# A change to a kernel

A Trainium2 kernel in raw Bass for eight cores. Each change is traced through the code before it is run; then its result is given, and at the end why.

## The inputs

From the reference program:

~~~python
D_MODEL = 2048
BATCH = 8
SEQ = 2048
DEPTH = 2
GATE_WIDTH = D_MODEL
SB_WIDTH = D_MODEL // 2
SB_HEAD_DIM = 128
SB_HEADS = SB_WIDTH // SB_HEAD_DIM
SB_BLOCK = 128
POOL_WIDTH = D_MODEL - SB_WIDTH
POOL_WINDOWS = (2, 4, 8, 16)
POOL_GROUPS = len(POOL_WINDOWS)
POOL_GROUP_DIM = POOL_WIDTH // POOL_GROUPS
EVEN_IN = 3 * SB_WIDTH + POOL_WIDTH + GATE_WIDTH
SCONV_WIDTH = D_MODEL // 2
SCONV_K = 3
CONF_WIDTH = D_MODEL - SCONV_WIDTH
CONF_K = 31
ODD_IN = 3 * SCONV_WIDTH + 2 * CONF_WIDTH + GATE_WIDTH
N_EVEN = (DEPTH + 1) // 2
N_ODD = DEPTH // 2
EPS = 1e-6
kernel_name = "hybrid_stickbreak_pool_shortconv_conformer"
def setup_inputs(seed: int = 0) -> dict:
    key = jax.random.key(seed)
    ks = jax.random.split(key, 20)
    f32 = jnp.float32
    nrm = lambda k, shape, s: jax.random.normal(k, shape, f32) * s
    return {
        "x": jax.random.normal(ks[0], (BATCH, SEQ, D_MODEL), f32),
        "ln_pre_even": 1.0 + nrm(ks[1], (N_EVEN, D_MODEL), 0.05),
        "w_in_even": nrm(ks[2], (N_EVEN, D_MODEL, EVEN_IN), D_MODEL ** -0.5),
        "pool_w": nrm(ks[3], (N_EVEN, POOL_GROUPS, POOL_GROUP_DIM, POOL_GROUP_DIM), POOL_GROUP_DIM ** -0.5),
        "pool_scale": 1.0 + nrm(ks[4], (N_EVEN, POOL_WIDTH), 0.1),
        "w_out_even": nrm(ks[5], (N_EVEN, D_MODEL, D_MODEL), D_MODEL ** -0.5),
        "ln_post_even": 1.0 + nrm(ks[6], (N_EVEN, D_MODEL), 0.05),
        "ln_pre_odd": 1.0 + nrm(ks[7], (N_ODD, D_MODEL), 0.05),
        "w_in_odd": nrm(ks[8], (N_ODD, D_MODEL, ODD_IN), D_MODEL ** -0.5),
        "sconv_w": nrm(ks[9], (N_ODD, SCONV_K, SCONV_WIDTH), SCONV_K ** -0.5),
        "dconv_w": nrm(ks[10], (N_ODD, CONF_K, CONF_WIDTH), CONF_K ** -0.5),
        "dconv_b": nrm(ks[11], (N_ODD, CONF_WIDTH), 0.02),
        "cnorm_g": 1.0 + nrm(ks[12], (N_ODD, CONF_WIDTH), 0.05),
        "cnorm_b": nrm(ks[13], (N_ODD, CONF_WIDTH), 0.02),
        "w_out_odd": nrm(ks[14], (N_ODD, D_MODEL, D_MODEL), D_MODEL ** -0.5),
        "ln_post_odd": 1.0 + nrm(ks[15], (N_ODD, D_MODEL), 0.05),
    }
~~~

## The kernel

This version passes the check below. Parts that the changes do not touch are left out, as marked.

~~~python
import numpy as np
from contextlib import ExitStack
import concourse.bass as bass
import concourse.mybir as mybir
from concourse.bass_utils import run_bass_kernel_spmd
F32 = mybir.dt.float32
BF16 = mybir.dt.bfloat16
F32R = mybir.dt.float32r
AF = mybir.ActivationFunctionType
ALU = mybir.AluOpType
S = 2048
D = 2048
EPS = 1e-6
QSCALE = float(1.0 / np.sqrt(128.0))
POOL_WINDOWS = (2, 4, 8, 16)
NEG = -1.0e30
class Tok:
    __slots__ = ("sem", "sid", "val")
    def __init__(self, sem, sid, val):
        self.sem, self.sid, self.val = sem, sid, val
class Chan:
    __slots__ = ("sem", "sid", "cnt")
    def __init__(self, sem, sid):
        self.sem, self.sid, self.cnt = sem, sid, 0
class Buf:
    __slots__ = ("w", "r", "old", "kids")
    def __init__(self, old=()):
        self.w = None
        self.r = {}
        self.old = list(old)
        self.kids = []
    def sub(self):
        b = Buf([self])
        self.kids.append(b)
        return b
class Eng:
    def __init__(self, h, sem, sid):
        self.h, self.sem, self.sid = h, sem, sid
        self.n = 0
        self.seen = {}
    def wait(self, tok):
        if tok is None:
            return
        if self.seen.get(tok.sid, 0) >= tok.val:
            return
        self.seen[tok.sid] = tok.val
        self.h.wait_ge(tok.sem, tok.val)
class K:
# ... lines 49 to 55 left out
        self.sp = self._eng("sp", nc.sync)
# ... lines 57 to 59 left out
    def new_sem(self, name):
        sem = self.st.enter_context(self.nc.semaphore(name))
        self._sid += 1
        return sem, self._sid
    def _eng(self, name, h):
        sem, sid = self.new_sem("s_" + name)
        return Eng(h, sem, sid)
    def chan(self):
        return Chan(*self.new_sem("d%d" % (self._sid + 1)))
    def place(self, name, shape, dt, off, nbytes):
        t = self.nc.alloc_sbuf_tensor_at(name, shape, dt, offset=off)
        lo, hi = off, off + nbytes
        b = Buf([o for l, h, o in self.places if l < hi and lo < h])
        self.places.append((lo, hi, b))
        return t, b
    def _old(self, eng, b):
        for o in b.old:
            if o.w is None and o.old:
                self._old(eng, o)
            for x in [o] + o.kids:
                eng.wait(x.w)
                for t in x.r.values():
                    eng.wait(t)
    def _deps(self, eng, reads, writes):
        for b in reads:
            eng.wait(b.w)
        for b in writes:
            if b.w is None:
                self._old(eng, b)
            eng.wait(b.w)
            for t in b.r.values():
                eng.wait(t)
    def _reg(self, tok, reads, writes):
        for b in reads:
            b.r[tok.sid] = tok
        for b in writes:
            b.w = tok
            b.r = {}
    def op(self, eng, fns, reads=(), writes=()):
        self._deps(eng, reads, writes)
        if not isinstance(fns, (list, tuple)):
            fns = [fns]
        ins = None
        for fn in fns:
            ins = fn()
        eng.n += 1
        ins.then_inc(eng.sem, 1)
        tok = Tok(eng.sem, eng.sid, eng.n)
        self._reg(tok, reads, writes)
        return tok
    def dma(self, eng, pairs, chan, reads=(), writes=()):
        self._deps(eng, reads, writes)
        if chan.cnt:
            eng.wait(Tok(chan.sem, chan.sid, chan.cnt))
        for out, in_ in pairs:
            chan.cnt += 16
            eng.h.dma_start(out=out, in_=in_).then_inc(chan.sem, 16)
        tok = Tok(chan.sem, chan.sid, chan.cnt)
        self.dma_last[chan.sid] = tok
        self._reg(tok, reads, writes)
        return tok
    def fence(self):
        toks = [Tok(e.sem, e.sid, e.n) for e in self.engs if e.n > 0] + list(self.dma_last.values())
        for e in self.engs:
            for t in toks:
                e.wait(t)
def build(layers=(0, 1)):
    nc = bass.Bass("TRN2", target_bir_lowering=False)
    def din(name, shape, dt=F32):
        return nc.dram_tensor(name, shape, dt, kind="ExternalInput").ap()
    x_in = din("x", [S, D])
    out_d = nc.dram_tensor("out", [S, D], F32, kind="ExternalOutput").ap()
    x1_d = nc.dram_tensor("x1s", [S, D], F32, kind="Internal").ap()
# ... lines 133 to 137 left out
    w1c = din("w1c", [8, 16, 128, 256])
    w1g = din("w1g", [8, 16, 128, 128])
    w1s = din("w1s", [8, 16, 128, 512])
    w1o = din("w1o", [4, 16, 128, 512])
# ... lines 142 to 145 left out
    with ExitStack() as st:
        k = K(nc, st)
        pe, act, dve, pool, sp = k.pe, k.act, k.dve, k.pool, k.sp
        T, A, V, G = nc.tensor, nc.scalar, nc.vector, nc.gpsimd
        MUL, ADD, SUB = ALU.mult, ALU.add, ALU.subtract
        BASE = 16512
        pos = {"c": BASE}
        def const(name, cols, dt, size):
            t = nc.alloc_sbuf_tensor_at(name, [128, cols], dt, offset=pos["c"])
            pos["c"] += (cols * size + 31) // 32 * 32
            return t
# ... lines 157 to 160 left out
        bones = const("bones", 128, F32, 4)
# ... lines 162 to 165 left out
        AB = R1o + 65536
        assert AB + 79200 <= 229344, AB
        cb_, fmb, epsb = Buf(), Buf(), Buf()
        R0 = nc.alloc_sbuf_tensor_at("R0", [128, 16, 2048], BF16, offset=R0o)
        R1 = nc.alloc_sbuf_tensor_at("R1", [128, 16, 2048], BF16, offset=R1o)
        Rc = nc.alloc_sbuf_tensor_at("Rc", [128, 32, 512], F32, offset=R0o)
        Ry = nc.alloc_sbuf_tensor_at("Ry", [128, 16, 2048], BF16, offset=R0o)
        banks = [st.enter_context(nc.psum_tensor("ps%d" % i, [128, 512], F32))[:, :] for i in range(8)]
        bankb = [Buf() for _ in range(8)]
        uid = {"n": 0}
        def place(name, shape, dt, off):
            size = 2 if dt == BF16 else 4
            n = size
            for s_ in shape[1:]:
                n *= s_
            uid["n"] += 1
            assert off + n <= 79200, (name, off + n)
            return k.place("%s_%d" % (name, uid["n"]), shape, dt, AB + off, n)
        psc = fm[:, 0:8]
        def swv(c, kk):
            return fm[:, 8 + c * 3 + kk: 9 + c * 3 + kk]
        def dbv(g):
            return fm[:, 32 + g:33 + g]
        def cgv(g):
            return fm[:, 64 + g:65 + g]
        def cbv(g):
            return fm[:, 96 + g:97 + g]
        invc = fm[:, 128:192]
        chs = k.chan()
        cst, cstb = place("cst", [128, 416], F32, 77024)
        k.dma(sp, [(cst[:], cst_d)], chs, writes=[cstb])
        k.dma(sp, [(fm[:], fm_d)], k.chan(), writes=[fmb])
        k.op(dve, lambda: V.tensor_copy(out=identb[:], in_=cst[:, 0:128]), reads=[cstb], writes=[cb_])
        k.op(dve, lambda: V.tensor_copy(out=negm[:], in_=cst[:, 128:256]), reads=[cstb], writes=[cb_])
        k.op(dve, lambda: V.tensor_copy(out=bones[:].bitcast(F32R), in_=cst[:, 256:384]), reads=[cstb], writes=[cb_])
        k.op(dve, lambda: V.tensor_copy(out=id32[:], in_=cst[:, 384:416]), reads=[cstb], writes=[cb_])
        k.op(dve, lambda: V.memset(epsc[:], EPS), writes=[epsb])
        onesR = bones[:].bitcast(F32R)
        nb = {"n": 0}
        def next_bank(lo, hi):
            b = lo + nb["n"] % (hi - lo)
            nb["n"] += 1
            return b
        def wview(src):
            return src.rearrange("dc p c -> p dc c")
        def proj(b, w, wb, c0, rhs, rb, lo, n=512):
            fns = [lambda dc=dc: T.matmul(banks[b][:, 0:n], lhsT=w[:, dc, c0:c0 + 128], rhs=rhs[:, dc, lo:lo + n],
                                          start=(dc == 0), stop=(dc == 15)) for dc in range(16)]
            k.op(pe, fns, reads=[wb] + rb, writes=[bankb[b]])
        def rstd_of(ss, dst, b):
            k.op(act, lambda: A.activation(out=dst, in_=ss, func=AF.Sqrt, scale=1.0 / D, bias=epsc[:, 0:1]),
                 reads=[b, epsb], writes=[b])
            k.op(dve, lambda: V.reciprocal(out=dst, in_=dst), reads=[b], writes=[b])
        def tr_evac(xn, xnb, dst, i, dstb, b0, b1):
            for hf, (bk, eng) in enumerate(((b0, act), (b1, dve))):
                pv = banks[bk].bitcast(BF16)
# ... lines 222 to 233 left out
        h1b = [[Buf(), Buf()] for _ in range(16)]
        def tgb(hb, tg):
            return [x for i in range(tg * 4, tg * 4 + 4) for x in hb[i]]
        yb = [[Buf() for _ in range(4)] for _ in range(16)]
        def y0(c, lo, hi):
            return R1[:, c, lo:hi]
        wgs = [place("wg", [128, 16, 512], BF16, 16384 * j) for j in range(2)]
# ... lines 241 to 245 left out
        gch = k.chan()
        def gate_load(b, t, tb, ch, pieces=1, after=None):
            if pieces == 1:
                k.dma(pool, [(t[:, :, 0:512], wview(w0g[b]))], ch, writes=[tb])
        def gate_unit(b, t, tb, cc, tg, bk):
            c = b * 4 + cc
            proj(bk, t, tb, cc * 128, R0, tgb(h0b, tg), tg * 512)
            k.op(act, lambda: A.activation(out=y0(c, tg * 512, (tg + 1) * 512), in_=banks[bk], func=AF.Silu),
                 reads=[bankb[bk]], writes=[yb[c][tg]])
# ... lines 255 to 257 left out
        def st_load(n):
            i = 15 - n
            t, tb = xt[n % 3]
            k.dma(sp, [(t[:], x_in[i * 128:(i + 1) * 128, :])], xc[n % 3], writes=[tb])
            if n == 0:
                k.dma(sp, [(gpre[:], gb_d[0])], gch, writes=[gpreb])
# ... lines 264 to 276 left out
        for p_ in range(4):
            pool.wait(xt[min(p_, 2)][1].w)
            k.dma(pool, [(wg0[:, p_ * 4:p_ * 4 + 4, :], w0g[0][p_ * 4:p_ * 4 + 4].rearrange("dc p c -> p dc c"))],
                  wpc[p_], writes=[wpb[p_]])
# ... lines 281 to 311 left out
        def wh_load(h):
            k.dma(pool, [(wh[h % 2][0][:], wview(w0h[h]))], whc[h % 2], writes=[wh[h % 2][1]])
# ... lines 314 to 337 left out
        def pj_bank():
            b = 6 + pj["n"] % 2
            pj["n"] += 1
            return b
        def pe_raw(fns, reads, writes):
            k._deps(pe, reads, writes)
            for fn in fns:
                fn()
        def head_units(h):
            P = h % 2
# ... lines 348 to 425 left out
        def s_t(s):
            n, bt = s["n"], 3 + s["id"] % 2
            a, ab = At[s["id"] % 4]
            at, atb = ATt[s["id"] % 4]
            fns = [lambda q=q: T.matmul(banks[bt][:, q * 128:(q + 1) * 128], lhsT=a[:, q * 128:(q + 1) * 128],
                                        rhs=identb[:], start=True, stop=True) for q in range(n // 128)]
            k.op(pe, fns, reads=[ab, cb_], writes=[bankb[bt]])
            k.op(act, lambda: A.activation(out=at[:, 0:n], in_=banks[bt][:, 0:n], func=AF.Copy),
                 reads=[bankb[bt]], writes=[atb])
# ... lines 435 to 458 left out
                    def g3_unit(cc, tg):
                        gate_unit(3, g3["t"], g3["b"], cc, tg, pj_bank())
# ... lines 461 to 490 left out
        U = [[place("U", [128, 528], F32, 2112 * (2 * c + j)) for j in range(2)] for c in range(4)]
# ... lines 492 to 496 left out
        wob = [None] * 4
# ... lines 498 to 544 left out
        for pas in range(2):
# ... lines 546 to 551 left out
            for tg in (3, 2, 1, 0):
                for gi in (2 * pas, 2 * pas + 1):
# ... lines 554 to 558 left out
                    if len(pend) > 1:
                        pool_lin(*pend.pop(0))
                if pas == 1 and tg > 0:
                    b = 4 - tg
                    wob[b] = [Buf(tgb(h0b, tg))]
                    k.dma(pool, [(R0[:, :, tg * 512:(tg + 1) * 512], wview(w0o[b]))], woch[b], writes=wob[b])
        pool_lin(*pend.pop(0))
        def wo0(dg, fc):
            if dg == 0:
                return blk0[fc // 8][0][:, fc % 8, :]
            tg = 4 - dg
            return R0[:, fc, tg * 512:(tg + 1) * 512]
        def out_phase(xin, xinb, ysrc, ybufs, wo, wob, gp, gpb, xrs, xrc, tmps, nbk, dst_d, dstb, stc, nxt=None):
            pend_n = []
            for n in range(16):
                i = 15 - n
                tg = i // 4
                xr, xrb = xrs[n % len(xrs)]
                k.dma(sp, [(xr[:], xin[i * 128:(i + 1) * 128, :])], xrc[n % len(xrs)],
                      reads=([xinb[i]] if xinb is not None else []), writes=[xrb])
                sb4 = Buf()
                s4 = stat[:, 32 + 4 * (n % 4):36 + 4 * (n % 4)]
                bks = []
                for dg in range(4):
                    bk = next_bank(0, nbk)
                    bks.append(bk)
                    fns = [lambda fc=fc: T.matmul(banks[bk], lhsT=ysrc(fc, i * 128, (i + 1) * 128), rhs=wo(dg, fc),
                                                  start=(fc == 0), stop=(fc == 15)) for fc in range(16)]
                    k.op(pe, fns, reads=ybufs(tg) + wob[dg], writes=[bankb[bk]])
                    tmp, tmpb = tmps[dg % 2]
                    k.op(act, lambda: A.activation(out=tmp[:], in_=banks[bk], func=AF.Square,
                                                   accum_out=s4[:, dg:dg + 1]),
                         reads=[bankb[bk], stc[n % 4]], writes=[tmpb, sb4])
                    if nxt is not None and dg == 1 and len(pend_n) > 1:
                        pend_n.pop(0)()
                rs = stat[:, 64 + 2 * (n % 4):65 + 2 * (n % 4)]
                k.op(dve, lambda: V.tensor_reduce(out=rs, in_=s4, axis=mybir.AxisListType.X, op=ADD),
                     reads=[sb4, stc[n % 4]], writes=[sb4])
                rstd_of(rs, rs, sb4)
                for dg in range(4):
                    bk = bks[dg]
                    tmp, tmpb = tmps[dg % 2]
                    sl = slice(dg * 512, (dg + 1) * 512)
                    k.op(dve, lambda: V.scalar_tensor_tensor(out=tmp[:], in0=banks[bk], scalar=rs, in1=gp[:, sl],
                                                             op0=MUL, op1=MUL),
                         reads=[bankb[bk], sb4, gpb], writes=[tmpb])
                    k.op(pool, lambda: G.tensor_tensor(out=xr[:, sl], in0=xr[:, sl], in1=tmp[:], op=ADD),
                         reads=[xrb, tmpb], writes=[xrb])
                stc[n % 4] = sb4
                k.dma(sp, [(dst_d[i * 128:(i + 1) * 128, :], xr[:])], xrc[n % len(xrs)], reads=[xrb],
                      writes=([dstb[i]] if dstb is not None else []))
                if nxt is not None:
                    pend_n.append(nxt(n, i, xr, xrb))
            for f in pend_n:
                f()
        stc = [Buf() for _ in range(4)]
        x1b = [Buf() for _ in range(16)]
        gpre1, gpre1b = place("gpre", [128, 2048], F32, 36928)
        k.dma(sp, [(gpre1[:], gb_d[2])], gch, writes=[gpre1b])
        xrs = [place("xr", [128, 2048], F32, 8192 * j) for j in range(2)]
        xn1 = [place("xn", [128, 2048], BF16, 16384 + 4096 * j) for j in range(2)]
        tmps = [place("tmp", [128, 512], F32, 73792 + 2048 * j) for j in range(2)]
        w1cs = [place("w1c", [128, 16, 256], BF16, 45120), None]
        w1cc = [k.chan(), k.chan()]
        k.dma(pool, [(w1cs[0][0][:], wview(w1c[0]))], w1cc[0], writes=[w1cs[0][1]])
        for i in range(16):
            for hf in range(2):
                h1b[i][hf] = Buf([yb[c][i // 4] for c in range(16)])
        def next_norm(n, i, xr, xrb):
            xnt, xnb = xn1[n % 2]
            b = Buf()
# ... lines 630 to 632 left out
            rstd_of(ss, rs, b)
            k.op(dve, lambda: V.scalar_tensor_tensor(out=xnt[:], in0=xr[:], scalar=rs, in1=gpre1[:], op0=MUL, op1=MUL),
                 reads=[xrb, b, gpre1b], writes=[xnb])
            return lambda: tr_evac(xnt, xnb, R1, i, h1b, 6, 7)
        if layers == (0,):
            out_phase(x_in, None, y0, lambda tg: [yb[c][tg] for c in range(16)], wo0, wob, gpost, gpostb, xrs,
                      [k.chan(), k.chan()], tmps, 6, out_d, None, stc)
            k.fence()
            return nc
        out_phase(x_in, None, y0, lambda tg: [yb[c][tg] for c in range(16)], wo0, wob, gpost, gpostb, xrs,
                  [k.chan(), k.chan()], tmps, 6, x1_d, x1b, stc, nxt=next_norm)
        allwo = [b for l in wob for b in l]
        Rcb = [Buf(allwo) for _ in range(32)]
        w1cs[1] = place("w1c", [128, 16, 256], BF16, 57408)
        Zt = [[place("Z", [128, 520], F32, 2080 * (4 * j + g)) for g in range(4)] for j in range(2)]
        wt, wtb = place("wt", [128, 1152], F32, 25856)
        Wd = [place("Wd", [128, 1152], F32, o) for o in (16640, 21248, 38656)]
        dt_, dtb = place("dt", [128, 4, 512], F32, 65600)
        sig = [place("sig", [128, 512], F32, 73792 + 2048 * j) for j in range(2)]
        cps = [place("cp", [128, 512], F32, 30464 + 2048 * j) for j in range(2)]
        sqs = [place("sq", [128, 512], F32, 34560 + 2048 * j) for j in range(2)]
        zch = [k.chan(), k.chan()]
        dbuf = [dtb.sub() for _ in range(4)]
        def w1c_load(c):
            k.dma(pool, [(w1cs[c % 2][0][:], wview(w1c[c]))], w1cc[c % 2], writes=[w1cs[c % 2][1]])
        w1c_load(1)
        k.dma(sp, [(wt[:], wt_d)], k.chan(), writes=[wtb])
        for j in range(2):
            for g in range(4):
                k.op(dve, lambda: V.memset(Zt[j][g][0][:, 512:520], 0.0), writes=[Zt[j][g][1]])
        ab = {"n": 0}
        def stage_a(c):
            w, wb = w1cs[c % 2]
            for tg in (3, 2, 1, 0):
                b1, b2 = ab["n"] % 4, (ab["n"] + 1) % 4
                ab["n"] += 2
                sg, sgb = sig[tg % 2]
                proj(b1, w, wb, 128, R1, tgb(h1b, tg), tg * 512)
                k.op(act, lambda: A.activation(out=sg[:], in_=banks[b1], func=AF.Sigmoid), reads=[bankb[b1]],
                     writes=[sgb])
                proj(b2, w, wb, 0, R1, tgb(h1b, tg), tg * 512)
                k.op(dve, lambda: V.tensor_tensor(
                    out=dt_[:, :, tg * 128:(tg + 1) * 128].bitcast(F32R),
                    in0=banks[b2].rearrange("p (u j) -> p j u", j=4),
                    in1=sg[:].rearrange("p (u j) -> p j u", j=4), op=MUL),
                    reads=[bankb[b2], sgb], writes=[dbuf[tg]])
            if c + 2 < 8:
                w1c_load(c + 2)
            pairs, zb = [], []
            for g in range(4):
                z, b = Zt[c % 2][g]
                zb.append(b)
                for j in range(4):
                    pairs.append((z[32 * j:32 * j + 32, 0:512], dt_[32 * g:32 * g + 32, j, :]))
            k.dma(sp, pairs, zch[c % 2], reads=dbuf, writes=zb)
        def build_w(gg):
            w, wb = Wd[gg % 3]
            k.op(dve, lambda: V.tensor_tensor(
                out=w[:].rearrange("p (a c) -> p a c", c=32).bitcast(F32R),
                in0=id32[:].unsqueeze(1).broadcast_to([128, 36, 32]),
                in1=wt[:, gg * 36:gg * 36 + 36].unsqueeze(2).broadcast_to([128, 36, 32]), op=MUL),
                reads=[cb_, wtb], writes=[wb])
        def stage_conv(c):
            for g in range(4):
                gg = 4 * c + g
                w, wb = Wd[gg % 3]
                z, zb = Zt[c % 2][g]
                bk = 4 + gg % 2
                build_w(gg)
                fns = [lambda du=du: T.matmul(banks[bk], lhsT=w[:, du * 128:(du + 1) * 128].bitcast(F32R),
                                              rhs=z[:, du:du + 512].bitcast(F32R), start=(du == 0), stop=(du == 8))
                       for du in range(9)]
                k.op(pe, fns, reads=[wb, zb], writes=[bankb[bk]])
                k.op(act, lambda: A.activation(out=Rc[:, gg, :], in_=banks[bk], func=AF.Identity, bias=dbv(gg)),
                     reads=[bankb[bk], fmb], writes=[Rcb[gg]])
                cp, cpb = cps[gg % 2]
                sq, sqb = sqs[gg % 2]
                k.op(dve, lambda: V.tensor_copy(out=cp[:].bitcast(F32R), in_=Rc[:, gg, :]), reads=[Rcb[gg]],
                     writes=[cpb])
                k.op(act, lambda: A.activation(out=sq[:].bitcast(F32R), in_=Rc[:, gg, :], func=AF.Square),
                     reads=[Rcb[gg]], writes=[sqb])
                if stq:
                    stq.pop(0)()
                stq.append(lambda gg=gg, cp=cp, cpb=cpb, sq=sq, sqb=sqb: stats(gg, cp, cpb, sq, sqb))
        stq = []
        def stats(gg, cp, cpb, sq, sqb):
            k.op(pe, lambda: T.matmul(banks[6], lhsT=onesR, rhs=cp[:].bitcast(F32R), start=(gg == 0),
                                      stop=(gg == 31)), reads=[cb_, cpb], writes=[bankb[6]])
            k.op(pe, lambda: T.matmul(banks[7], lhsT=onesR, rhs=sq[:].bitcast(F32R), start=(gg == 0),
                                      stop=(gg == 31)), reads=[cb_, sqb], writes=[bankb[7]])
        for c in range(8):
            stage_a(c)
            if c > 0:
                stage_conv(c - 1)
        wgo = (45120, 49216, 53312)
        wg1 = [place("wg1", [128, 16, 128], BF16, o) for o in wgo]
        wg1c = [k.chan() for _ in range(3)]
        def wg1_load(c):
            k.dma(pool, [(wg1[c % 3][0][:], wview(w1g[c]))], wg1c[c % 3], writes=[wg1[c % 3][1]])
        for c in range(3):
            wg1_load(c)
        gs = [place("gs", [128, 2048], F32, o) for o in (57408, 65600, 32800)]
        gsb = [[gs[j][1].sub() for _ in range(4)] for j in range(3)]
        def gate1(c, lo, hi):
            for tg in (3, 2, 1, 0):
                bk = next_bank(lo, hi)
                proj(bk, wg1[c % 3][0], wg1[c % 3][1], 0, R1, tgb(h1b, tg), tg * 512)
                k.op(act, lambda: A.activation(out=gs[c % 3][0][:, tg * 512:(tg + 1) * 512], in_=banks[bk],
                                               func=AF.Silu), reads=[bankb[bk]], writes=[gsb[c % 3][tg]])
            if c + 3 < 8:
                wg1_load(c + 3)
        gate1(0, 0, 4)
        stage_conv(7)
        stq.pop(0)()
        mean, meanb = place("mean", [128, 512], F32, 73792)
        rstd, rstdb = place("rstd", [128, 512], F32, 75840)
        k.op(act, lambda: A.activation(out=mean[:], in_=banks[6], func=AF.Copy), reads=[bankb[6]], writes=[meanb])
        k.op(dve, lambda: V.tensor_tensor(out=rstd[:], in0=mean[:], in1=mean[:], op=MUL), reads=[meanb],
             writes=[rstdb])
        k.op(dve, lambda: V.scalar_tensor_tensor(out=rstd[:], in0=banks[7], scalar=EPS, in1=rstd[:], op0=ADD,
                                                 op1=SUB), reads=[bankb[7], rstdb], writes=[rstdb])
        k.op(act, lambda: A.activation(out=rstd[:], in_=rstd[:], func=AF.Sqrt), reads=[rstdb], writes=[rstdb])
        k.op(dve, lambda: V.reciprocal(out=rstd[:], in_=rstd[:]), reads=[rstdb], writes=[rstdb])
        yp = [place("yp", [128, 4, 512], F32, o) for o in (16416, 24608)]
        ypc = [k.chan(), k.chan()]
        w1ss = [place("w1s", [128, 16, 512], BF16, 0), None]
        w1sc = [k.chan(), k.chan()]
        k.dma(pool, [(w1ss[0][0][:], wview(w1s[0]))], w1sc[0], writes=[w1ss[0][1]])
        yab = [Buf() for _ in range(8)]
        ybb = [[Buf() for _ in range(4)] for _ in range(8)]
        def ln_chunk(c):
            for g in range(4):
                gg = 4 * c + g
                r = Rc[:, gg, :]
                k.op(dve, lambda: V.tensor_tensor(out=r, in0=r, in1=mean[:], op=SUB), reads=[meanb, Rcb[gg]],
                     writes=[Rcb[gg]])
                k.op(dve, lambda: V.tensor_tensor(out=r, in0=r, in1=rstd[:], op=MUL), reads=[rstdb, Rcb[gg]],
                     writes=[Rcb[gg]])
                k.op(act, lambda: A.activation(out=r, in_=r, func=AF.Silu, scale=cgv(gg), bias=cbv(gg)),
                     reads=[Rcb[gg], fmb], writes=[Rcb[gg]])
            y, ypb = yp[c % 2]
            pairs = [(y[32 * g:32 * g + 32, r, :], Rc[32 * r:32 * r + 32, 4 * c + g, :])
                     for g in range(4) for r in range(4)]
            k.dma(sp, pairs, ypc[c % 2], reads=[Rcb[4 * c + g] for g in range(4)], writes=[ypb])
            o = Ry[:, 2 * c, :].rearrange("p (u r) -> p u r", r=4)
            g_ = gs[c % 3][0][:].rearrange("p (u r) -> p u r", r=4)
            yab[c].old = [Rcb[4 * c + g] for g in range(4)]
            for tg in range(4):
                ybb[c][tg].old = [Rcb[4 * c + g] for g in range(4)]
            k.op(dve, lambda: V.tensor_tensor(out=o, in0=y[:].rearrange("p r u -> p u r"), in1=g_, op=MUL),
                 reads=[ypb] + gsb[c % 3], writes=[yab[c]])
        ln_chunk(0)
        for c in range(1, 8):
            gate1(c, 0, 6)
            ln_chunk(c)
        w1ss[1] = place("w1s", [128, 16, 512], BF16, 16416)
        def w1s_load(c):
            k.dma(pool, [(w1ss[c % 2][0][:], wview(w1s[c]))], w1sc[c % 2], writes=[w1ss[c % 2][1]])
        w1s_load(1)
        Tt, Ttb_ = place("Tt", [128, 2056], F32, 32800)
        Ttb = [Ttb_.sub() for _ in range(5)]
        acc = [place("acc", [128, 512], F32, 41024 + 2048 * j) for j in range(2)]
        bcs = [place("bcs", [128, 512], F32, 45120 + 2048 * j) for j in range(2)]
        hct = [place("hct", [128, 512], F32, 49216 + 2048 * j) for j in range(2)]
        sgt = [place("sgt", [128, 512], F32, 53312 + 2048 * j) for j in range(2)]
        k.op(dve, lambda: V.memset(Tt[:, 2048:2056], 0.0), writes=[Ttb[4]])
        w1ob = [None] * 4
        w1oc = [k.chan() for _ in range(4)]
        w1ot = [None] * 4
        un = {"n": 0}
        for c in range(8):
            w, wb = w1ss[c % 2]
            if c == 6:
                w1ot[0] = place("wo1", [128, 16, 512], BF16, 57408)
                w1ob[0] = [w1ot[0][1]]
                k.dma(pool, [(w1ot[0][0][:], wview(w1o[0]))], w1oc[0], writes=w1ob[0])
            if c == 7:
                w1ot[1] = place("wo1", [128, 16, 512], BF16, 0)
                w1ob[1] = [w1ot[1][1]]
                k.dma(pool, [(w1ot[1][0][:], wview(w1o[1]))], w1oc[1], writes=w1ob[1])
            for tg in (3, 2, 1, 0):
                p_ = un["n"] % 2
                un["n"] += 1
                lo = tg * 512
                rb = tgb(h1b, tg)
                (sg, sgb), (bc, bcb), (hh, hhb), (ac, acb) = sgt[p_], bcs[p_], hct[p_], acc[p_]
                bk = next_bank(0, 8)
                proj(bk, w, wb, 384, R1, rb, lo)
# ... lines 821 to 823 left out
                proj(bk2, w, wb, 128, R1, rb, lo)
                k.op(dve, lambda: V.tensor_tensor(out=bc[:], in0=banks[bk2], in1=sg[:], op=MUL),
                     reads=[bankb[bk2], sgb], writes=[bcb])
                bk3 = next_bank(0, 8)
                proj(bk3, w, wb, 0, R1, rb, lo)
                k.op(act, lambda: A.activation(out=hh[:], in_=banks[bk3], func=AF.Copy), reads=[bankb[bk3]],
                     writes=[hhb])
                bk4 = next_bank(0, 8)
                proj(bk4, w, wb, 256, R1, rb, lo)
                k.op(dve, lambda: V.tensor_tensor(out=Tt[:, lo:lo + 512], in0=banks[bk4], in1=hh[:], op=MUL),
                     reads=[bankb[bk4], hhb], writes=[Ttb[tg]])
                k.op(dve, lambda: V.tensor_scalar(out=ac[:], in0=Tt[:, lo:lo + 512], scalar1=swv(c, 2), scalar2=None,
                                                  op0=MUL), reads=[Ttb[tg], fmb], writes=[acb])
                for sh, kk in ((1, 1), (2, 0)):
                    k.op(dve, lambda: V.scalar_tensor_tensor(out=ac[:], in0=Tt[:, lo + sh:lo + sh + 512],
                                                             scalar=swv(c, kk), in1=ac[:], op0=MUL, op1=ADD),
                         reads=[Ttb[tg], Ttb[tg + 1], fmb, acb], writes=[acb])
                k.op(dve, lambda: V.tensor_tensor(out=Ry[:, 2 * c + 1, lo:lo + 512], in0=ac[:], in1=bc[:], op=MUL),
                     reads=[acb, bcb], writes=[ybb[c][tg]])
                if c == 7 and tg >= 2:
                    b = 5 - tg
                    w1ob[b] = [Buf(tgb(h1b, tg))]
                    k.dma(pool, [(R1[:, :, lo:lo + 512], wview(w1o[b]))], w1oc[b], writes=w1ob[b])
            if c + 2 < 8:
                w1s_load(c + 2)
        def wo1(dg, fc):
            if dg < 2:
                return w1ot[dg][0][:, fc, :]
            tg = 5 - dg
            return R1[:, fc, tg * 512:(tg + 1) * 512]
        order1 = [c for c in range(8, 16)] + list(range(8))
        def y1(fi, lo, hi):
            fc = order1[fi]
            c16 = 2 * fc + 1 if fc < 8 else 2 * (fc - 8)
            return Ry[:, c16, lo:hi]
        gp1, gp1b = place("gpost", [128, 2048], F32, 16416)
        k.dma(sp, [(gp1[:], gb_d[3])], gch, writes=[gp1b])
        xr1 = [place("xr", [128, 2048], F32, 24608 + 8192 * j) for j in range(3)]
        tmp1 = [place("tmp", [128, 512], F32, 49184 + 2048 * j) for j in range(2)]
        out_phase(x1_d, x1b, y1, lambda tg: yab + [ybb[c][tg] for c in range(8)], lambda dg, fi: wo1(dg, order1[fi]),
                  w1ob, gp1, gp1b, xr1, [k.chan() for _ in range(3)], tmp1, 8, out_d, None, stc)
        k.fence()
    return nc
def _tile(w):
    return np.ascontiguousarray(w.reshape(16, 128, w.shape[1]))
def prep_weights(ln_pre_even, w_in_even, pool_w, pool_scale, w_out_even, ln_post_even,
# ... lines 870 to 874 left out
    wo1 = np.asarray(w_out_odd, f)[0]
# ... lines 876 to 883 left out
    m["w1c"] = np.stack([_tile(np.concatenate([W1[:, 3072 + c * 128:3072 + (c + 1) * 128],
                                               W1[:, 4096 + c * 128:4096 + (c + 1) * 128]], axis=1)) for c in range(8)])
    m["w1g"] = np.stack([_tile(W1[:, 5120 + (8 + c) * 128:5120 + (9 + c) * 128]) for c in range(8)])
    m["w1s"] = np.stack([_tile(np.concatenate([W1[:, c * 128:(c + 1) * 128], W1[:, 1024 + c * 128:1024 + (c + 1) * 128],
                                               W1[:, 2048 + c * 128:2048 + (c + 1) * 128],
                                               W1[:, 5120 + c * 128:5120 + (c + 1) * 128]], axis=1)) for c in range(8)])
    m["w1o"] = np.stack([_tile(wo1[:, b * 512:(b + 1) * 512]) for b in range(4)])
    gvs = [ln_pre_even, ln_post_even, ln_pre_odd, ln_post_odd]
    m["gb"] = np.stack([np.ascontiguousarray(np.broadcast_to(np.asarray(g, f)[0][None, :], (128, 2048))) for g in gvs])
    def rc(v):
        return np.tile(np.asarray(v, f)[0].reshape(32, 32).T, (4, 1))
# ... lines 895 to 905 left out
    wt = np.zeros((4, 32, 32, 9, 4), f)
    for du in range(9):
# ... lines 908 to 913 left out
    cst = np.zeros((128, 416), f)
# ... lines 915 to 935 left out
~~~

## The check

Each version is built for the chip and then run in the instruction-level simulator with its race detector on. The run must end, and the outputs must be finite and agree with the reference within bounds. A version can fail by a data race, a semaphore race, a deadlock, NaN or inf, wrong values, a read of memory that it has not written, or a refusal by the build. The simulator fills memory that was never written with NaN and refuses most reads of bytes that still belong to an earlier tile.

## Change 1, to the kernel above

~~~diff
--- before.py
+++ after.py
@@ -197,10 +197,9 @@
         k.dma(sp, [(fm[:], fm_d)], k.chan(), writes=[fmb])
         k.op(dve, lambda: V.tensor_copy(out=identb[:], in_=cst[:, 0:128]), reads=[cstb], writes=[cb_])
         k.op(dve, lambda: V.tensor_copy(out=negm[:], in_=cst[:, 128:256]), reads=[cstb], writes=[cb_])
-        k.op(dve, lambda: V.tensor_copy(out=bones[:].bitcast(F32R), in_=cst[:, 256:384]), reads=[cstb], writes=[cb_])
+        k.op(dve, lambda: V.tensor_copy(out=bones[:], in_=cst[:, 256:384]), reads=[cstb], writes=[cb_])
         k.op(dve, lambda: V.tensor_copy(out=id32[:], in_=cst[:, 384:416]), reads=[cstb], writes=[cb_])
         k.op(dve, lambda: V.memset(epsc[:], EPS), writes=[epsb])
-        onesR = bones[:].bitcast(F32R)
         nb = {"n": 0}
         def next_bank(lo, hi):
             b = lo + nb["n"] % (hi - lo)
@@ -568,7 +567,7 @@
                 return blk0[fc // 8][0][:, fc % 8, :]
             tg = 4 - dg
             return R0[:, fc, tg * 512:(tg + 1) * 512]
-        def out_phase(xin, xinb, ysrc, ybufs, wo, wob, gp, gpb, xrs, xrc, tmps, nbk, dst_d, dstb, stc, nxt=None):
+        def out_phase(xin, xinb, ysrc, ybufs, wo, wob, gp, gpb, xrs, xrc, tmps, nbk, dst_d, dstb, stc, nxt=None, tail=()):
             pend_n = []
             for n in range(16):
                 i = 15 - n
@@ -609,7 +608,12 @@
                       writes=([dstb[i]] if dstb is not None else []))
                 if nxt is not None:
                     pend_n.append(nxt(n, i, xr, xrb))
-            for f in pend_n:
+            tail = list(tail)
+            for f in pend_n[:-1]:
+                f()
+            for f in tail[:2]:
+                f()
+            for f in pend_n[-1:] + tail[2:]:
                 f()
         stc = [Buf() for _ in range(4)]
         x1b = [Buf() for _ in range(16)]
@@ -639,91 +643,91 @@
                       [k.chan(), k.chan()], tmps, 6, out_d, None, stc)
             k.fence()
             return nc
+        sig = [place("sig", [128, 512], F32, 53312 + 2048 * j) for j in range(2)]
+        dt_, dtb = place("dt", [128, 4, 512], F32, 28736)
+        dbuf = [dtb.sub() for _ in range(4)]
+        ab = {"n": 0}
+        def w1c_load(c):
+            k.dma(pool, [(w1cs[c % 2][0][:], wview(w1c[c]))], w1cc[c % 2], writes=[w1cs[c % 2][1]])
+        def glu(c, tg):
+            w, wb = w1cs[c % 2]
+            b1, b2 = ((4, 5), (0, 1), (2, 3))[ab["n"] % 3]
+            ab["n"] += 1
+            sg, sgb = sig[tg % 2]
+            proj(b1, w, wb, 128, R1, tgb(h1b, tg), tg * 512)
+            k.op(act, lambda: A.activation(out=sg[:], in_=banks[b1], func=AF.Sigmoid), reads=[bankb[b1]],
+                 writes=[sgb])
+            proj(b2, w, wb, 0, R1, tgb(h1b, tg), tg * 512)
+            k.op(dve, lambda: V.tensor_tensor(
+                out=dt_[:, :, tg * 128:(tg + 1) * 128].bitcast(F32R),
+                in0=banks[b2].rearrange("p (u j) -> p j u", j=4),
+                in1=sg[:].rearrange("p (u j) -> p j u", j=4), op=MUL),
+                reads=[bankb[b2], sgb], writes=[dbuf[tg]])
         out_phase(x_in, None, y0, lambda tg: [yb[c][tg] for c in range(16)], wo0, wob, gpost, gpostb, xrs,
-                  [k.chan(), k.chan()], tmps, 6, x1_d, x1b, stc, nxt=next_norm)
+                  [k.chan(), k.chan()], tmps, 6, x1_d, x1b, stc, nxt=next_norm,
+                  tail=[lambda tg=tg: glu(0, tg) for tg in (3, 2, 1, 0)])
         allwo = [b for l in wob for b in l]
         Rcb = [Buf(allwo) for _ in range(32)]
         w1cs[1] = place("w1c", [128, 16, 256], BF16, 57408)
         Zt = [[place("Z", [128, 520], F32, 2080 * (4 * j + g)) for g in range(4)] for j in range(2)]
-        wt, wtb = place("wt", [128, 1152], F32, 25856)
-        Wd = [place("Wd", [128, 1152], F32, o) for o in (16640, 21248, 38656)]
-        dt_, dtb = place("dt", [128, 4, 512], F32, 65600)
-        sig = [place("sig", [128, 512], F32, 73792 + 2048 * j) for j in range(2)]
-        cps = [place("cp", [128, 512], F32, 30464 + 2048 * j) for j in range(2)]
-        sqs = [place("sq", [128, 512], F32, 34560 + 2048 * j) for j in range(2)]
-        zch = [k.chan(), k.chan()]
-        dbuf = [dtb.sub() for _ in range(4)]
-        def w1c_load(c):
-            k.dma(pool, [(w1cs[c % 2][0][:], wview(w1c[c]))], w1cc[c % 2], writes=[w1cs[c % 2][1]])
+        wt, wtb = place("wt", [128, 1152], F32, 36928)
+        Wd = [place("Wd", [128, 1152], F32, o) for o in (16640, 21248, 65600)]
+        sqs = [place("sq", [128, 512], F32, 70208 + 2048 * j) for j in range(2)]
+        acs, acsb = place("acs", [128, 512], F32, 74304)
+        acq, acqb = place("acq", [128, 512], F32, 76352)
+        zch = [[k.chan() for _ in range(4)] for _ in range(2)]
         w1c_load(1)
         k.dma(sp, [(wt[:], wt_d)], k.chan(), writes=[wtb])
         for j in range(2):
             for g in range(4):
-                k.op(dve, lambda: V.memset(Zt[j][g][0][:, 512:520], 0.0), writes=[Zt[j][g][1]])
-        ab = {"n": 0}
-        def stage_a(c):
-            w, wb = w1cs[c % 2]
-            for tg in (3, 2, 1, 0):
-                b1, b2 = ab["n"] % 4, (ab["n"] + 1) % 4
-                ab["n"] += 2
-                sg, sgb = sig[tg % 2]
-                proj(b1, w, wb, 128, R1, tgb(h1b, tg), tg * 512)
-                k.op(act, lambda: A.activation(out=sg[:], in_=banks[b1], func=AF.Sigmoid), reads=[bankb[b1]],
-                     writes=[sgb])
-                proj(b2, w, wb, 0, R1, tgb(h1b, tg), tg * 512)
-                k.op(dve, lambda: V.tensor_tensor(
-                    out=dt_[:, :, tg * 128:(tg + 1) * 128].bitcast(F32R),
-                    in0=banks[b2].rearrange("p (u j) -> p j u", j=4),
-                    in1=sg[:].rearrange("p (u j) -> p j u", j=4), op=MUL),
-                    reads=[bankb[b2], sgb], writes=[dbuf[tg]])
-            if c + 2 < 8:
-                w1c_load(c + 2)
-            pairs, zb = [], []
+                k.op(pool, lambda: G.memset(Zt[j][g][0][:, 512:520], 0.0), writes=[Zt[j][g][1]])
+        k.op(pool, lambda: G.memset(acs[:], 0.0), writes=[acsb])
+        k.op(pool, lambda: G.memset(acq[:], 0.0), writes=[acqb])
+        def z_load(c):
             for g in range(4):
                 z, b = Zt[c % 2][g]
-                zb.append(b)
-                for j in range(4):
-                    pairs.append((z[32 * j:32 * j + 32, 0:512], dt_[32 * g:32 * g + 32, j, :]))
-            k.dma(sp, pairs, zch[c % 2], reads=dbuf, writes=zb)
+                k.dma(sp, [(z[32 * j:32 * j + 32, 0:512], dt_[32 * g:32 * g + 32, j, :]) for j in range(4)],
+                      zch[c % 2][g], reads=dbuf, writes=[b])
         def build_w(gg):
+            if gg >= 32:
+                return
             w, wb = Wd[gg % 3]
             k.op(dve, lambda: V.tensor_tensor(
                 out=w[:].rearrange("p (a c) -> p a c", c=32).bitcast(F32R),
                 in0=id32[:].unsqueeze(1).broadcast_to([128, 36, 32]),
                 in1=wt[:, gg * 36:gg * 36 + 36].unsqueeze(2).broadcast_to([128, 36, 32]), op=MUL),
                 reads=[cb_, wtb], writes=[wb])
-        def stage_conv(c):
-            for g in range(4):
-                gg = 4 * c + g
-                w, wb = Wd[gg % 3]
-                z, zb = Zt[c % 2][g]
-                bk = 4 + gg % 2
-                build_w(gg)
-                fns = [lambda du=du: T.matmul(banks[bk], lhsT=w[:, du * 128:(du + 1) * 128].bitcast(F32R),
-                                              rhs=z[:, du:du + 512].bitcast(F32R), start=(du == 0), stop=(du == 8))
-                       for du in range(9)]
-                k.op(pe, fns, reads=[wb, zb], writes=[bankb[bk]])
-                k.op(act, lambda: A.activation(out=Rc[:, gg, :], in_=banks[bk], func=AF.Identity, bias=dbv(gg)),
-                     reads=[bankb[bk], fmb], writes=[Rcb[gg]])
-                cp, cpb = cps[gg % 2]
-                sq, sqb = sqs[gg % 2]
-                k.op(dve, lambda: V.tensor_copy(out=cp[:].bitcast(F32R), in_=Rc[:, gg, :]), reads=[Rcb[gg]],
-                     writes=[cpb])
-                k.op(act, lambda: A.activation(out=sq[:].bitcast(F32R), in_=Rc[:, gg, :], func=AF.Square),
-                     reads=[Rcb[gg]], writes=[sqb])
-                if stq:
-                    stq.pop(0)()
-                stq.append(lambda gg=gg, cp=cp, cpb=cpb, sq=sq, sqb=sqb: stats(gg, cp, cpb, sq, sqb))
-        stq = []
-        def stats(gg, cp, cpb, sq, sqb):
-            k.op(pe, lambda: T.matmul(banks[6], lhsT=onesR, rhs=cp[:].bitcast(F32R), start=(gg == 0),
-                                      stop=(gg == 31)), reads=[cb_, cpb], writes=[bankb[6]])
-            k.op(pe, lambda: T.matmul(banks[7], lhsT=onesR, rhs=sq[:].bitcast(F32R), start=(gg == 0),
-                                      stop=(gg == 31)), reads=[cb_, sqb], writes=[bankb[7]])
-        for c in range(8):
-            stage_a(c)
-            if c > 0:
-                stage_conv(c - 1)
+        def conv(gg):
+            c, g = divmod(gg, 4)
+            w, wb = Wd[gg % 3]
+            z, zb = Zt[c % 2][g]
+            bk = 6 + gg % 2
+            fns = [lambda du=du: T.matmul(banks[bk], lhsT=w[:, du * 128:(du + 1) * 128].bitcast(F32R),
+                                          rhs=z[:, du:du + 512].bitcast(F32R), start=(du == 0), stop=(du == 8))
+                   for du in range(9)]
+            k.op(pe, fns, reads=[wb, zb], writes=[bankb[bk]])
+            build_w(gg + 3)
+            k.op(act, lambda: A.activation(out=Rc[:, gg, :], in_=banks[bk], func=AF.Identity, bias=dbv(gg)),
+                 reads=[bankb[bk], fmb], writes=[Rcb[gg]])
+            sq, sqb = sqs[gg % 2]
+            k.op(act, lambda: A.activation(out=sq[:], in_=Rc[:, gg, :], func=AF.Square),
+                 reads=[Rcb[gg]], writes=[sqb])
+            k.op(pool, lambda: G.tensor_tensor(out=acs[:], in0=acs[:], in1=Rc[:, gg, :], op=ADD),
+                 reads=[Rcb[gg], acsb], writes=[acsb])
+            k.op(pool, lambda: G.tensor_tensor(out=acq[:], in0=acq[:], in1=sq[:], op=ADD),
+                 reads=[sqb, acqb], writes=[acqb])
+        for gg in range(3):
+            build_w(gg)
+        z_load(0)
+        w1c_load(2)
+        for c in range(1, 8):
+            for n_, tg in enumerate((3, 2, 1, 0)):
+                glu(c, tg)
+                if c < 7:
+                    conv(4 * (c - 1) + n_)
+            z_load(c)
+            if c + 2 < 8:
+                w1c_load(c + 2)
         wgo = (45120, 49216, 53312)
         wg1 = [place("wg1", [128, 16, 128], BF16, o) for o in wgo]
         wg1c = [k.chan() for _ in range(3)]
@@ -731,36 +735,39 @@
             k.dma(pool, [(wg1[c % 3][0][:], wview(w1g[c]))], wg1c[c % 3], writes=[wg1[c % 3][1]])
         for c in range(3):
             wg1_load(c)
-        gs = [place("gs", [128, 2048], F32, o) for o in (57408, 65600, 32800)]
+        for g in range(4):
+            conv(24 + g)
+        gs = [place("gs", [128, 2048], F32, o) for o in (28736, 57408, 65600)]
         gsb = [[gs[j][1].sub() for _ in range(4)] for j in range(3)]
-        def gate1(c, lo, hi):
+        def gate1(c):
             for tg in (3, 2, 1, 0):
-                bk = next_bank(lo, hi)
+                bk = next_bank(0, 6)
                 proj(bk, wg1[c % 3][0], wg1[c % 3][1], 0, R1, tgb(h1b, tg), tg * 512)
                 k.op(act, lambda: A.activation(out=gs[c % 3][0][:, tg * 512:(tg + 1) * 512], in_=banks[bk],
                                                func=AF.Silu), reads=[bankb[bk]], writes=[gsb[c % 3][tg]])
             if c + 3 < 8:
                 wg1_load(c + 3)
-        gate1(0, 0, 4)
-        stage_conv(7)
-        stq.pop(0)()
-        mean, meanb = place("mean", [128, 512], F32, 73792)
-        rstd, rstdb = place("rstd", [128, 512], F32, 75840)
-        k.op(act, lambda: A.activation(out=mean[:], in_=banks[6], func=AF.Copy), reads=[bankb[6]], writes=[meanb])
-        k.op(dve, lambda: V.tensor_tensor(out=rstd[:], in0=mean[:], in1=mean[:], op=MUL), reads=[meanb],
-             writes=[rstdb])
-        k.op(dve, lambda: V.scalar_tensor_tensor(out=rstd[:], in0=banks[7], scalar=EPS, in1=rstd[:], op0=ADD,
-                                                 op1=SUB), reads=[bankb[7], rstdb], writes=[rstdb])
-        k.op(act, lambda: A.activation(out=rstd[:], in_=rstd[:], func=AF.Sqrt), reads=[rstdb], writes=[rstdb])
-        k.op(dve, lambda: V.reciprocal(out=rstd[:], in_=rstd[:]), reads=[rstdb], writes=[rstdb])
-        yp = [place("yp", [128, 4, 512], F32, o) for o in (16416, 24608)]
-        ypc = [k.chan(), k.chan()]
-        w1ss = [place("w1s", [128, 16, 512], BF16, 0), None]
+        yp = [place("yp", [128, 4, 512], F32, o) for o in (16384, 36928)]
+        ypc = [[k.chan() for _ in range(4)] for _ in range(2)]
+        mean, meanb = place("mean", [128, 512], F32, 24576)
+        rstd, rstdb = place("rstd", [128, 512], F32, 26624)
+        ypb = [[yp[j][1].sub() for _ in range(4)] for j in range(2)]
         w1sc = [k.chan(), k.chan()]
-        k.dma(pool, [(w1ss[0][0][:], wview(w1s[0]))], w1sc[0], writes=[w1ss[0][1]])
+        def ln_prep():
+            for bk, a_, b_ in ((6, acs, acsb), (7, acq, acqb)):
+                k.op(pe, lambda: T.matmul(banks[bk], lhsT=bones[:], rhs=a_[:], start=True, stop=True),
+                     reads=[cb_, b_], writes=[bankb[bk]])
+            k.op(act, lambda: A.activation(out=mean[:], in_=banks[6], func=AF.Copy), reads=[bankb[6]],
+                 writes=[meanb])
+            k.op(dve, lambda: V.tensor_tensor(out=rstd[:], in0=mean[:], in1=mean[:], op=MUL), reads=[meanb],
+                 writes=[rstdb])
+            k.op(dve, lambda: V.scalar_tensor_tensor(out=rstd[:], in0=banks[7], scalar=EPS, in1=rstd[:], op0=ADD,
+                                                     op1=SUB), reads=[bankb[7], rstdb], writes=[rstdb])
+            k.op(act, lambda: A.activation(out=rstd[:], in_=rstd[:], func=AF.Sqrt), reads=[rstdb], writes=[rstdb])
+            k.op(dve, lambda: V.reciprocal(out=rstd[:], in_=rstd[:]), reads=[rstdb], writes=[rstdb])
         yab = [Buf() for _ in range(8)]
         ybb = [[Buf() for _ in range(4)] for _ in range(8)]
-        def ln_chunk(c):
+        def ln_a(c):
             for g in range(4):
                 gg = 4 * c + g
                 r = Rc[:, gg, :]
@@ -768,30 +775,52 @@
                      writes=[Rcb[gg]])
                 k.op(dve, lambda: V.tensor_tensor(out=r, in0=r, in1=rstd[:], op=MUL), reads=[rstdb, Rcb[gg]],
                      writes=[Rcb[gg]])
+        def ln_b(c):
+            for g in range(4):
+                gg = 4 * c + g
+                r = Rc[:, gg, :]
                 k.op(act, lambda: A.activation(out=r, in_=r, func=AF.Silu, scale=cgv(gg), bias=cbv(gg)),
                      reads=[Rcb[gg], fmb], writes=[Rcb[gg]])
-            y, ypb = yp[c % 2]
-            pairs = [(y[32 * g:32 * g + 32, r, :], Rc[32 * r:32 * r + 32, 4 * c + g, :])
-                     for g in range(4) for r in range(4)]
-            k.dma(sp, pairs, ypc[c % 2], reads=[Rcb[4 * c + g] for g in range(4)], writes=[ypb])
+                y = yp[c % 2][0]
+                k.dma(sp, [(y[32 * g:32 * g + 32, r_, :], Rc[32 * r_:32 * r_ + 32, gg, :]) for r_ in range(4)],
+                      ypc[c % 2][g], reads=[Rcb[gg]], writes=[ypb[c % 2][g]])
+        def ln_c(c):
+            y = yp[c % 2][0]
             o = Ry[:, 2 * c, :].rearrange("p (u r) -> p u r", r=4)
             g_ = gs[c % 3][0][:].rearrange("p (u r) -> p u r", r=4)
             yab[c].old = [Rcb[4 * c + g] for g in range(4)]
             for tg in range(4):
                 ybb[c][tg].old = [Rcb[4 * c + g] for g in range(4)]
             k.op(dve, lambda: V.tensor_tensor(out=o, in0=y[:].rearrange("p r u -> p u r"), in1=g_, op=MUL),
-                 reads=[ypb] + gsb[c % 3], writes=[yab[c]])
-        ln_chunk(0)
-        for c in range(1, 8):
-            gate1(c, 0, 6)
-            ln_chunk(c)
+                 reads=ypb[c % 2] + gsb[c % 3], writes=[yab[c]])
+        gate1(0)
+        for g in range(4):
+            conv(28 + g)
+        w1ss = [place("w1s", [128, 16, 512], BF16, 0), None]
+        k.dma(pool, [(w1ss[0][0][:], wview(w1s[0]))], w1sc[0], writes=[w1ss[0][1]])
+        gate1(1)
+        ln_prep()
+        ln_a(0)
+        ln_b(0)
+        gate1(2)
+        ln_a(1)
+        ln_c(0)
+        for c in range(3, 8):
+            ln_b(c - 2)
+            gate1(c)
+            ln_a(c - 1)
+            ln_c(c - 2)
+        ln_b(6)
+        ln_a(7)
+        ln_b(7)
+        ln_c(6)
         w1ss[1] = place("w1s", [128, 16, 512], BF16, 16416)
         def w1s_load(c):
             k.dma(pool, [(w1ss[c % 2][0][:], wview(w1s[c]))], w1sc[c % 2], writes=[w1ss[c % 2][1]])
         w1s_load(1)
-        Tt, Ttb_ = place("Tt", [128, 2056], F32, 32800)
+        Tt, Ttb_ = place("Tt", [128, 2056], F32, 65600)
         Ttb = [Ttb_.sub() for _ in range(5)]
-        acc = [place("acc", [128, 512], F32, 41024 + 2048 * j) for j in range(2)]
+        acc = [place("acc", [128, 512], F32, 74304 + 2048 * j) for j in range(2)]
         bcs = [place("bcs", [128, 512], F32, 45120 + 2048 * j) for j in range(2)]
         hct = [place("hct", [128, 512], F32, 49216 + 2048 * j) for j in range(2)]
         sgt = [place("sgt", [128, 512], F32, 53312 + 2048 * j) for j in range(2)]
@@ -803,9 +832,11 @@
         for c in range(8):
             w, wb = w1ss[c % 2]
             if c == 6:
-                w1ot[0] = place("wo1", [128, 16, 512], BF16, 57408)
-                w1ob[0] = [w1ot[0][1]]
-                k.dma(pool, [(w1ot[0][0][:], wview(w1o[0]))], w1oc[0], writes=w1ob[0])
+                w1ot[0] = [place("wo1", [128, 8, 512], BF16, o) for o in (32800, 57408)]
+                w1ob[0] = [w1ot[0][0][1], w1ot[0][1][1]]
+                for hf in range(2):
+                    k.dma(pool, [(w1ot[0][hf][0][:], wview(w1o[0][hf * 8:hf * 8 + 8]))], k.chan(),
+                          writes=[w1ob[0][hf]])
             if c == 7:
                 w1ot[1] = place("wo1", [128, 16, 512], BF16, 0)
                 w1ob[1] = [w1ot[1][1]]
@@ -832,6 +863,8 @@
                 proj(bk4, w, wb, 256, R1, rb, lo)
                 k.op(dve, lambda: V.tensor_tensor(out=Tt[:, lo:lo + 512], in0=banks[bk4], in1=hh[:], op=MUL),
                      reads=[bankb[bk4], hhb], writes=[Ttb[tg]])
+                if c == 0 and tg == 3:
+                    ln_c(7)
                 k.op(dve, lambda: V.tensor_scalar(out=ac[:], in0=Tt[:, lo:lo + 512], scalar1=swv(c, 2), scalar2=None,
                                                   op0=MUL), reads=[Ttb[tg], fmb], writes=[acb])
                 for sh, kk in ((1, 1), (2, 0)):
@@ -847,8 +880,10 @@
             if c + 2 < 8:
                 w1s_load(c + 2)
         def wo1(dg, fc):
-            if dg < 2:
-                return w1ot[dg][0][:, fc, :]
+            if dg == 0:
+                return w1ot[0][fc // 8][0][:, fc % 8, :]
+            if dg == 1:
+                return w1ot[1][0][:, fc, :]
             tg = 5 - dg
             return R1[:, fc, tg * 512:(tg + 1) * 512]
         order1 = [c for c in range(8, 16)] + list(range(8))
@@ -858,8 +893,8 @@
             return Ry[:, c16, lo:hi]
         gp1, gp1b = place("gpost", [128, 2048], F32, 16416)
         k.dma(sp, [(gp1[:], gb_d[3])], gch, writes=[gp1b])
-        xr1 = [place("xr", [128, 2048], F32, 24608 + 8192 * j) for j in range(3)]
-        tmp1 = [place("tmp", [128, 512], F32, 49184 + 2048 * j) for j in range(2)]
+        xr1 = [place("xr", [128, 2048], F32, o) for o in (24608, 40992, 49184)]
+        tmp1 = [place("tmp", [128, 512], F32, 65600 + 2048 * j) for j in range(2)]
         out_phase(x1_d, x1b, y1, lambda tg: yab + [ybb[c][tg] for c in range(8)], lambda dg, fi: wo1(dg, order1[fi]),
                   w1ob, gp1, gp1b, xr1, [k.chan() for _ in range(3)], tmp1, 8, out_d, None, stc)
         k.fence()
~~~

### Trace

1. Hunks in order.
- `bones` is written as plain F32 and `onesR` is removed.
- `out_phase` gains `tail`, run around the last entry of `pend_n`.
- `sig` (53312) and `dt_` (28736) are placed before layer 0's `out_phase`. `glu` uses bank pairs (4,5), (0,1), (2,3).
- `wt`, `Wd`, `sqs` move; `cps` goes; `acs`, `acq` are new. `zch` becomes 8 channels. Pad memsets move to pool.
- `conv(gg)` uses banks 6 and 7; statistics accumulate on pool. `build_w` runs three ahead.
- `gs`, `yp`, `mean`, `rstd` move. `ln_chunk` splits into `ln_a`, `ln_b`, `ln_c`; `ypc` becomes 8 channels.
- `Tt`, `acc`, `w1ot[0]` (two halves), `xr1`, `tmp1` move. `ln_c(7)` runs inside the short-conv loop.

2. Tail order. Does `glu` read R1 columns not yet transposed? At the end of n=15 the last pending closure is i=0. `tail[:2]` holds tg 3 and 2, which read `h1b[12..15]` and `h1b[8..11]`; those writes are emitted already. tg 1 and 0 follow `pend_n[-1:]`, so tg 0 sees `h1b[0]` with its token. With `nxt` absent both lists are empty and the slices are harmless. `glu(0)` uses only `w1cs[0]`; the still-None `w1cs[1]` is not touched.

3. Early placement of `sig` and `dt_`. Their addresses may cover tiles that `out_phase` still reads (those placements are left out). `place` stores the overlapping Buf objects, while `_old` reads `x.w` and `x.r` at first write. That first write is in the tail, after every n=15 matmul and norm is emitted, so late readers are included. For `dbuf`, `_old` recurses through the unwritten `dtb`. `sig` starts at 53312, where `w1cs[0]` (45120+8192) ends; `dt_` starts above `xn1`'s end, 24576.

4. Conv-phase map in bytes: Z 0..16640; Wd 16640..21248..25856; dt 28736..36928; wt 36928..41536; w1c 45120..53312; sig to 57408; w1c to 65600; Wd[2] to 70208; sqs to 74304; acs to 76352; acq to 78400. The limit is 79200 and nothing live overlaps. The old `cst` at 77024 is listed in acq's `old`.

5. Loops by hand. c=1: `glu(1,3)` writes `dbuf[3]` and waits for the four `zch[0][g]` reads registered by `z_load(0)`. `conv(0)` reads `Zt[0][0]`. c=1..6 cover gg 0..23. `z_load(7)` writes `Zt[1]`, last read by conv 20..23 in c=6. Then `conv(24+g)` takes `Zt[0]` from `z_load(6)`, and `conv(28+g)` takes `Zt[1]`. All 32 are summed once. Each Z matmul waits on the DMA token, and that DMA's issue waited on the pool memset of columns 512..519, so the pad is ordered too. A token is the full 4·16 per load, and the next use of that channel waits for the prior count.

6. Weights. `build_w(0..2)` come first and `build_w(gg+3)` follows the PE op of `conv(gg)`. The slot is the same and the PE reader is in `wb.r`. gg ≥ 32 returns. `w1c_load(2)` follows all of `glu(0)`; `w1c_load(3)` follows `glu(1)`; the loads reach 7.

7. Statistics. Is anything lost when PSUM accumulation goes? Pool zeros `acs` and `acq`, then each add both reads and writes the Buf, so `pool.wait` takes its own previous semaphore. The Trainium skill's GPSIMD reference requires such a wait only across cores; here it is present anyway. Pool operands are all SBUF, F32, [128,512]. `sqs` reuse makes Act wait on the pool reader. The final matmul is F32 by F32 in both operands, 512 columns, one bank, `start=True, stop=True`. The matrix product of the sum equals the sum of products, so scaling is as before. `bones` is no longer read as F32R in printed code; left-out lines cannot be checked for `onesR`.

8. Bank 6 in `ln_prep`: its last user is `conv(30)`, bank 7's is `conv(31)`, both read by Act, and `bankb` gives PE that wait. `gate1` stays in 0..5. Mean and variance steps keep their waits.

9. Gate map. wg1 tiles 45120..57408 cover `w1cs[0]` and `sig`; the load waits on `glu(7)`'s DVE readers of `sig`. gs[0] lies over `dt_`: `_old` visits dtb's kids and hence `z_load(7)`'s reads. gs[1] lies over `w1cs[1]`, free after `glu(7)`. gs[2], 65600..73792, lies over Wd[2] and sqs and is first written in `gate1(2)`, after conv 31.

10. `yp[0]` at 16384 overlaps the last Z tile (14560..16640). Is that a race? Its first write is in `ln_b(0)`, after conv 31, and the Z Buf is in `old`. `mean` 24576..26624 and `rstd` to 28672 stop below gs[0]. `yp[1]` covers `wt`, whose last reader is `build_w(31)`.

11. Rotation. `gate1(3)` overwrites gs[0]; `ln_c(0)` is already emitted. At c=7, `gate1(7)` overwrites gs[1] after `ln_c(4)`. `ln_b(7)` overwrites `yp[1]` after `ln_c(5)`; `ln_b(6)` overwrites `yp[0]` after `ln_c(4)`. Each of chunks 0..7 gets a, b, c once and in order: `ln_a(2)`, then `ln_b(2)` at c=4, then `ln_c(2)` in that trip.

12. In-place output. `Ry` row 2c covers Rc rows 4c and 4c+1. `ln_c` sets `yab[c].old` to the four `Rcb`, whose `r` holds all four DMA reads. `ybb[7].old` is set during c=0, before c=7 uses it, and `ybb[0].old` earlier still.

13. Late `ln_c(7)` reads `yp[1]` (36928..45120) and gs[1] (57408..65600). By then w1ss[1] is 16416..32800, Tt 65600..73824, acc 74304..78400, bcs/hct/sgt 45120..57408. None meets those ranges. w1ss[1] does cover `yp[0]`, gs[0]'s head, mean and rstd, but `ln_c(6)` and `ln_a(7)` precede the load. w1ss[0] (0..16384) is placed after conv 31.

14. Output weights. At c=6 the halves 32800..40992 and 57408..65600 replace `yp[1]`, gs[0]'s tail and gs[1], after `ln_c(7)`. `fc // 8`, `fc % 8` match the split `w1o[0][hf*8:hf*8+8]`, and both Bufs are in `w1ob[0]`. xr1 occupies 24608..32800 and 40992..57376, gp1 16416..24608, tmp1 65600..69696; none hits a live weight.

15. Deadlock: every wait names a token from an instruction emitted earlier, so emission order itself is a valid schedule. Semaphores grow by 14 (6 + 6 + 2). The printed channels are a few dozen against the 256 in the Trainium skill's overview.

16. Forecast: no printed line yields a fault. The riskiest new access is the late `ln_c(7)` read of `yp[1]` and gs[1], closed by `ypb[c % 2] + gsb[c % 3]` as reads and by the disjoint ranges in step 13. What remains is an unseen use of `onesR` or an unseen untracked tile under `dt_` or `sig`. A pass is expected.

Verdict before the run: it passes the check (chance of passing: 87 in 100).

### Result

The version passed the check. It also gave the right result on a Trainium2 chip.

## Why change 1 passed

A near version failed with a data race:

~~~text
RaceCondition: Single-core race (core 0)
READ(gs_87_19318) without proper synchronization with prior op WRITE(w1s_94_20585) that updates d56 to 16, but this READ only waited on d56 >= 0. The prior op is SDMA packets on SWDGE queue 0 (qPoolDynamic) engines 0,1,2,3,4,5,6,7,8,9,10,11,12,13,14,15 (#42 on engine 0).
Prior Instruction I-20595 :  PL DMACopy out=[dt.bfloat16@w1s_94_20585_set:[[8192, 128], [512, 16], [1, 512]]] in=[dt.float32@w1s_set+1048576:[[512, 128], [65536, 16], [1, 512]]] queue=qPoolDynamic mode=Copy oob_is_err=True cce_op=AluOpType.bypass single_packet=False ant_dge_precooked=False  update:S[d56]+=16
[cut]
~~~

From that version to this one:

~~~diff
--- before.py
+++ after.py
@@ -738,5 +738,5 @@
         for g in range(4):
             conv(24 + g)
-        gs = [place("gs", [128, 2048], F32, o) for o in (57408, 28736, 65600)]
+        gs = [place("gs", [128, 2048], F32, o) for o in (28736, 57408, 65600)]
         gsb = [[gs[j][1].sub() for _ in range(4)] for j in range(3)]
         def gate1(c):
@@ -894,6 +894,6 @@
         gp1, gp1b = place("gpost", [128, 2048], F32, 16416)
         k.dma(sp, [(gp1[:], gb_d[3])], gch, writes=[gp1b])
-        xr1 = [place("xr", [128, 2048], F32, 24608 + 8192 * j) for j in range(3)]
-        tmp1 = [place("tmp", [128, 512], F32, 49184 + 2048 * j) for j in range(2)]
+        xr1 = [place("xr", [128, 2048], F32, o) for o in (24608, 40992, 49184)]
+        tmp1 = [place("tmp", [128, 512], F32, 65600 + 2048 * j) for j in range(2)]
         out_phase(x1_d, x1b, y1, lambda tg: yab + [ybb[c][tg] for c in range(8)], lambda dg, fi: wo1(dg, order1[fi]),
                   w1ob, gp1, gp1b, xr1, [k.chan() for _ in range(3)], tmp1, 8, out_d, None, stc)
~~~

The easiest place to break is the delayed `ln_c(7)`. It runs inside the short-conv loop and is emitted after `w1s_load(1)`, the load of `w1ss[1]` at 16416..32800. It reads `gs[7 % 3]`, which is `gs[1]`. The `old` list makes a new tile's first write wait only for accesses registered before it. The `reads` of `ln_c(7)` wait for the Act writes in `gsb` and the `ypb` DMAs, and never for a later tile at the same address. Only disjoint addresses protect this late read.

Here `gs = [place(... for o in (28736, 57408, 65600)]` puts `gs[1]` at 57408..65600, clear of `w1ss[1]`. The tile at 28736 is `gs[0]`, whose last reader `ln_c(6)` is emitted before the load.

The near version had (57408, 28736, 65600), so `gs[1]` was 28736..36928 and shared 28736..32800 with `w1ss[1]`. The message names this pair: the read of `gs_87_19318` against I-20595, a write of `w1s_94_20585`. Its source offset 1048576 equals 16·128·512, so it is `w1s[1]`. The read "only waited on d56 >= 0". That the reader is `ln_c(7)` follows from the code, since the message cuts off its id. The rule comes from the code's `_old` and `_deps`, and the message confirms it.

The second hunk of that diff does not bear on this message. It removes another overlap of the same kind, found by reading the code: the near version had `xr1[1]` at 32800..40992, exactly the first half of `w1ot[0]`. Its load at n=1 would wait for the matmuls of n=0 only, while the matmuls from n=1 on still read those weights. The message does not report this pair.

The trace in hindsight. The forecast was right. Step 13 decided it: it lists `ln_c(7)`'s reads at 36928..45120 and 57408..65600, sets them against `w1ss[1]` at 16416..32800, and notes that `ln_c(6)` comes before the load that covers `gs[0]`'s head. Recounted, these hold. Step 14 rightly finds that the new `xr1` and `tmp1` miss the live weights, which is what the second hunk of the repair provides. Step 16 picks the same access as step 13. Of the two closures it names, the disjoint ranges carry the weight, because the near version has the `ypb` and `gsb` reads as well. Steps 3, 7 and 16 left open an unseen user of `onesR` and an unseen untracked tile under `dt_` or `sig`; the simulator pass settles both for the checker, and the chip's right result shows no harm there.

To carry over. When a read is moved later than the first write of tiles placed after it, compare its byte ranges, with the rotation index worked out, against each such tile. A tracker that records overlaps at placement and waits at first write does not cover a read emitted afterwards.
